# A change to a kernel

A Trainium2 kernel in raw Bass. Each change is traced through the code before it is run; then its result is given, and at the end why.

## The inputs

From the reference program:

~~~python
D_MODEL = 1024
BATCH = 1
SEQ = 1024
DEPTH = 2
HEAD_DIM = 64
GRID_W = 64
RMS_EPS = 1e-6
NEG = -1e30
A_HEADS = 8
B_HEADS = 8
DILATED_BRANCHES = ((128, 1), (512, 4), (2048, 16))
WIN_BLOCK = 128
NA_ROWS = 8
NA_COLS = 16
C_HEADS = 16
Q_LORA = 384
KV_LORA = 128
QK_NOPE = 64
QK_ROPE = 32
V_DIM = 64
ROPE_THETA = 10000.0
Q_BLOCK = 128
T5_BUCKETS = 32
T5_MAX_DIST = 1024
T5_HEADS = max(A_HEADS, C_HEADS)
D_FF = -(-8 * D_MODEL // (3 * 256)) * 256
N_EVEN = (DEPTH + 1) // 2
N_ODD = DEPTH // 2
kernel_name = "hybrid_dilated_natten_mla_encoder"
_drawn_inputs = setup_inputs
def setup_inputs(seed: int = 0) -> dict:
    key = jax.random.key(seed)
    ks = jax.random.split(key, 20)
    f32 = jnp.float32
    def w(k, shape, fan_in):
        return jax.random.normal(k, shape, f32) * (fan_in ** -0.5)
    def gain(k, shape):
        return 1.0 + 0.01 * jax.random.normal(k, shape, f32)
    mix_a_b = (A_HEADS + B_HEADS) * HEAD_DIM
    return {
        "x": jax.random.normal(ks[0], (BATCH, SEQ, D_MODEL), f32),
        "t5_table": 0.1 * jax.random.normal(ks[1], (T5_BUCKETS, T5_HEADS), f32),
        "attn_norm": gain(ks[2], (DEPTH, D_MODEL)),
        "ffn_norm": gain(ks[3], (DEPTH, D_MODEL)),
        "even_w_in": w(ks[4], (N_EVEN, D_MODEL, 3 * mix_a_b), D_MODEL),
        "na_rpb": 0.1 * jax.random.normal(ks[5], (N_EVEN, B_HEADS, 2 * NA_ROWS - 1, 2 * NA_COLS - 1), f32),
        "even_w_out": w(ks[6], (N_EVEN, mix_a_b, D_MODEL), mix_a_b),
        "odd_w_in": w(ks[7], (N_ODD, D_MODEL, Q_LORA + KV_LORA + QK_ROPE), D_MODEL),
        "mla_q_norm": gain(ks[8], (N_ODD, Q_LORA)),
        "mla_w_uq": w(ks[9], (N_ODD, Q_LORA, C_HEADS * (QK_NOPE + QK_ROPE)), Q_LORA),
        "mla_kv_norm": gain(ks[10], (N_ODD, KV_LORA)),
        "mla_w_uk": w(ks[11], (N_ODD, KV_LORA, C_HEADS * QK_NOPE), KV_LORA),
        "mla_w_uv": w(ks[12], (N_ODD, KV_LORA, C_HEADS * V_DIM), KV_LORA),
        "odd_w_out": w(ks[13], (N_ODD, C_HEADS * V_DIM, D_MODEL), C_HEADS * V_DIM),
        "ffn_w_gate": w(ks[14], (DEPTH, D_MODEL, D_FF), D_MODEL),
        "ffn_w_up": w(ks[15], (DEPTH, D_MODEL, D_FF), D_MODEL),
        "ffn_w_down": w(ks[16], (DEPTH, D_FF, D_MODEL), D_FF),
        "final_norm": gain(ks[17], (D_MODEL,)),
    }
def setup_inputs(seed=0):
    import zlib
    import numpy as np
    out = dict(_drawn_inputs(seed))
    spreads = {}
    factors = {'t5_table': 4.676,
     'attn_norm': 8.0,
     'ffn_norm': 5.646,
     'na_rpb': 4.706,
     'mla_q_norm': 8.0,
     'mla_kv_norm': 8.0,
     'final_norm': 5.748}
    for name, (base, spread) in spreads.items():
        noise = np.random.default_rng([zlib.crc32(name.encode()), seed]).standard_normal(out[name].shape)
        drawn = base * np.exp(spread * noise) if base else spread * noise
        out[name] = __import__('jax').numpy.asarray(drawn.astype(out[name].dtype))
    for name, factor in factors.items():
        out[name] = (out[name] * factor).astype(out[name].dtype)
    return out
~~~

## The kernel

This version passes the check below. Parts that the changes do not touch are left out, as marked.

~~~python
from contextlib import ExitStack
import concourse.bass as bass
from concourse import mybir
F32 = mybir.dt.float32
F32R = mybir.dt.float32r
ALU = mybir.AluOpType
ACT = mybir.ActivationFunctionType
P = 128
SEQ = 1024
DM = 1024
KT = DM // P
HALF = SEQ // 2
QB = SEQ // P
HD = 64
# ... lines 15 to 17 left out
A_COLS = 3 * 8 * HD
QT, KVT, ROPE = 3, 1, 32
# ... lines 20 to 22 left out
GRID = 64
NROW = 14
PADW = 128
BIG = 3.0e38
TW = SEQ + SEQ - P
REL = 2 * SEQ
# ... lines 29 to 37 left out
ONEHOT, T5E, VREL, PADT = 0, 2 * SEQ, 4 * SEQ, 6 * SEQ
# ... lines 39 to 41 left out
BLOCKS = {"gate": (4, 5, 0, 1), "up": (0, 1, 2, 3), "down": (2, 3, 4, 5)}
UNITS = 18
FIRST_RESULTS = ((0, 0), (1, 0), (0, 1), (1, 1))
LO, HI = 0, 1
# ... lines 46 to 63 left out
PROJ = {"st0": 8, "st1": 8, "whi": 16, "ws": 16, "sc": 16, "xa": 16,
        "xr0": 2, "xr1": 3, "xr2": 3, "ol0": 3, "ol1": 3, "ol2": 1, "ol3": 1, "eh": 7, "el": 7, "nh": 1, "nl": 1}
LOOP = {"sb0": 2, "sb1": 2, "sb2": 2, "sb3": 2, "sb4": 2, "sb5": 2, "whi": UNITS, "ws": UNITS, "sm": 8, "pu": 14,
        "post": 14, "pc": 2, "sl": 4, "pr": 4, "ah": 4, "al": 4, "dn": 16, "xa": 16}
FFN = times(NFF - 1, LOOP)
for _k, _v in (("sb0", 3), ("sb1", 3), ("sb2", 4), ("sb3", 4), ("sb4", 3), ("sb5", 3), ("whi", 20), ("ws", 20),
# ... lines 70 to 77 stand in the diff
    ("ffn_0", FFN),
    ("norm_a1", {**NORM, "nh": 16, "nl": 16, "pk": 1}),
    ("latent", {"lw0": 1, "lw1": 1, "lw2": 1, "lw3": 1, "lw4": 1, "whi": 5, "ws": 5, "lt": 10, "raw": 10, "sq": 8,
                "sqm": 4, "ms": 4, "sr": 4, "rr": 4, "nt": 8, "nh": 8, "nl": 8, "cs": 5, "rp": 8, "kr_hi": 2,
                "kr_lo": 2}),
    ("attn_c", {"st0": 8 * PAIRS, "whi": 2 * PAIRS, "ws": 2 * PAIRS, "sw": QT * PAIRS}),
# ... lines 84 to 98 left out
def at(phase, sem, n, it=0, per=0):
    unit = 16 if sem in DMAS else 1
    v = (BASE[phase].get(sem, 0) + n) * unit
    assert v > 0
    return v if per == 0 else it * (per * unit) + v
def filler_even(t):
    pair, x = (t - 5) // NSTEP + 1, (t - 5) % NSTEP
    if t >= 5 and pair < PAIRS and x < 12 and x % 2 == 0:
        return pair, x // 2, 1
    return None
# ... lines 109 to 114 left out
def filler_c(t):
    pair, x = t // NSTEP + 1, t % NSTEP
# ... lines 117 to 127 stand in the diff
    return 4 * PAIRS + 4 * pair + PLAIN_C.index(n) + 1
def kept_c(pair, n):
    return 4 * PAIRS + 6 * pair + (ORDER_C if pair else (0, 1, 2, 4, 3, 5)).index(n) + 1
# ... lines 131 to 139 left out
def build(nc, x, t5, gains, w_even, rpb, w_even_out, w_odd, w_uq, w_uk, w_uv, w_odd_out, w_gate, w_up,
          w_down, eye, flip, onehot, cos, sin, mask_b, out):
    ctx = ExitStack()
    with ctx:
        def sb(name, shape, dt):
            return ctx.enter_context(nc.sbuf_tensor(name, shape, dt))
        xT = sb("xT", [P, KT * SEQ], F32)
        row = sb("row", [P, SEQ], F32)
        rstd = sb("rstd", [P, SEQ], F32)
        eye_t = sb("eye_t", [P, P], F32)
        flip_t = sb("flip_t", [P, P], F32)
        ones = sb("ones", [P, P], F32)
        gain = sb("gain", [P, 44], F32)
# ... lines 153 to 156 left out
        with ExitStack() as shared:
            def sh(name, shape, dt):
                return shared.enter_context(nc.sbuf_tensor(name, shape, dt))
# ... lines 160 to 172 left out
        hT = sb("hT", [P, 2, KT, SEQ], F32R)
        W = sb("W", [P, 2, 2, KT * P], F32R)
        with nc.sbuf_tensor("xin", [P, KT, SEQ], F32) as xin:
            pass
        kq = sb("kq", [P, 9, SEQ], F32R)
        vv = sb("vv", [P, QB, 2, P], F32R)
# ... lines 179 to 184 stand in the diff
        cos_t = stage[:, 1, :]
        def score(t):
            return xT[:, t % NSB * SEQ:(t % NSB + 1) * SEQ]
        def table(h):
            return xT[:, TB_0 + h % 2 * TW:TB_0 + (h % 2 + 1) * TW]
        psS = [ctx.enter_context(nc.psum_tensor(f"psS{b}", [P, SEQ], F32)) for b in range(2)]
        psD_all = ctx.enter_context(nc.psum_tensor("psD", [P, 4 * HALF], F32))
        psD = [psD_all[:, b * HALF:(b + 1) * HALF] for b in range(4)]
        psT, ps_o, ps_p = psD[0:2], psD[2], psD[3]
# ... lines 194 to 218 left out
        rel_c = nc.dram_tensor("rel_c", (16, REL), F32, kind="Internal").ap()
        offs = nc.dram_tensor("offs", (8 * 15, PADW), F32, kind="Internal").ap()
# ... lines 221 to 228 stand in the diff
                                  for j in range(1, KT)]
        def plain(eng):
            eng.sem_inc(S["passed"], 1)
        def wslot(w, s):
            return W[:, w, s, :] if w < 2 else kq[:, s, :]
        def even_w(pair, c, s):
            return pt[:, s * SEQ:(s + 1) * SEQ] if pair == 0 and c == 2 else W[:, (3 * pair + c) % 2, s, :]
# ... lines 236 to 254 left out
        def c_buffer(pair, n):
            if pair == 0 and n < 3:
                o = (SEQ, TB_0 + TW, 2 * SEQ)[n]
                return xT[:, o:o + SEQ].rearrange("p (s t) -> p s t", s=2).bitcast(F32R), "ev2"
            if pair == 0 and n == 3:
                return hT[:, :, QT, 0:HALF], "ev2"
# ... lines 261 to 274 stand in the diff
            return times_r[B11][:, d, s, :]
        def square_place(h, j):
            if j == 0:
                return rstd[:, h * HALF:(h + 1) * HALF]
# ... lines 279 to 287 left out
        def latent_of(s, k, h):
            return hT[:, s, k, h * HALF:(h + 1) * HALF] if k < QT else kq[:, 6 + s, h * HALF:(h + 1) * HALF]
        UNIT_C = ((3, 1), (3, 0), (0, 0), (1, 0), (2, 0), (0, 1), (1, 1), (2, 1))
        root_place = [block_t[:, b, :] for b in (2, 3, 2, 3)]
        latent_squares = [block_t[:, b, :] for b in (4, 5, 0, 1, 4, 0, 1, 4)]
        latent_temps = [psD[b] for b in (2, 2, 2, 1, 2, 2, 1, 2)]
# ... lines 294 to 305 stand in the diff
                pair, c = n // 3, n % 3
                if n >= 2:
                    sp.wait_ge(S["ws"], at("even", "ws", 2 * (n - 1)))
                col = pair // 4 * A_COLS + (8 * HD, 0, 16 * HD)[c] + pair % 4 * P
                sp.dma_start(stage[:, n % 2, :].rearrange("p (k c) -> p k c", k=KT),
                             w_even[:, col:col + P].rearrange("(k p) c -> p k c", p=P)).then_inc(S[f"st{n % 2}"], 16)
            def rel_table(rel, t0, h, head):
                if h >= 2:
                    sp.wait_ge(S["biased"], t0 + QB * (h - 1))
                src = bass.AP(tensor=rel.tensor, offset=head * REL, ap=[[1, P], [1, TW]])
                sp.dma_start(table(h), src).then_inc(S[f"tb{h % 2}"], 16)
            def offsets(head):
                if head:
                    sp.wait_ge(S["b_tab"], 2 * head)
                for d in range(2):
                    src = bass.AP(tensor=offs.tensor, offset=(head * 15 + d) * PADW,
# ... lines 322 to 344 left out
            def drain_loads(ph, t0, step, w, src, done):
# ... lines 346 to 352 left out
                if step == 9:
                    early_heads(ph, t0, (6,), ("scored", t0 + TILES - QB))
                    sp.wait_ge(S["biased"], t0 + TILES - QB)
                    if t0 == 0:
                        sp.wait_ge(S["b_tab"], 2 * QB)
# ... lines 358 to 362 left out
                if step == NSTEP + 1:
                    sp.wait_ge(S["biased"], t0 + TILES)
# ... lines 365 to 371 stand in the diff
                    if 2 * pair + e >= 3:
                        sp.wait_ge(S["scored"], QB * (2 * pair + e - 2))
                    rows = slice(e * HD, (e + 1) * HD)
                    if c == 0:
                        for d in range(2):
                            sp.dma_start(kh[d * HD:(d + 1) * HD, cols].bitcast(F32), b[rows, 0, :].bitcast(F32)).then_inc(sem, 16)
                            sp.dma_start(kl[d * HD:(d + 1) * HD, cols].bitcast(F32), b[rows, 1, :].bitcast(F32)).then_inc(sem, 16)
# ... lines 379 to 394 stand in the diff
                pair, step = t // NSTEP, t % NSTEP
                if t >= 6 and t % 2 == 0:
                    store_head(0, (t - 6) // 2)
                if t and filler_even(t - 1) and filler_even(t - 1)[2] and filler_even(t - 1)[1] < 4:
                    move_even(*filler_even(t - 1)[0:2])
# ... lines 400 to 416 left out
            def gate_up_blocks(ph, layer, part, it, o, free):
                w = (w_gate if part == "gate" else w_up)[layer]
                for j, f, kh in ((0, 0, 0), (1, 1, 0), (3, 1, 1), (2, 0, 1)):
# ... lines 420 to 423 left out
                    src = w[kh * HALF:(kh + 1) * HALF, bass.ds(c, P)].rearrange("(k p) c -> p k c", p=P)
# ... lines 425 to 538 left out
            for u in range(2 * KT):
                j, h = u % KT, 1 - u // KT
                sp.wait_ge(S["nt"], at("last", "nt", u + 1))
                o = j * SEQ + h * HALF
                sp.dma_start(out[:, o:o + HALF], xT[:, o:o + HALF]).then_inc(S[f"yo{u % 2}"], 16)
            for b in range(2):
                sp.wait_ge(S[f"yo{b}"], at("last", f"yo{b}", 8))
        @block.gpsimd
# ... lines 547 to 556 stand in the diff
                pool.wait_ge(S["whi"], at(ph, "whi", 2 * n + half + 1))
                pool.tensor_tensor(lo[:, c], stage[:, b, c], hi[:, c].bitcast(F32), ALU.subtract)\
                    .then_inc(S["ws"], 1)
            def even_split(n, half):
                if half == 0:
                    pool.wait_ge(S[f"st{n % 2}"], at("even", f"st{n % 2}", n // 2 + 1))
                    if n >= 3:
                        pool.wait_ge(S["prod"], max(6, 2 * (n - 1)))
# ... lines 565 to 584 left out
            def head_lo(ph, j):
                pool.wait_ge(S["eh"], at(ph, "eh", j + 1))
                lo = hT[:, 1, j, :]
# ... lines 588 to 615 left out
                pool.tensor_tensor(lo, src, hi.bitcast(F32), ALU.subtract).then_inc(S["ws"], 1)
# ... lines 617 to 651 left out
            def add_squares(ph, part):
                h = 1 - part
                for j in range(1, KT - 1):
                    pool.wait_ge(S["sq"], at(ph, "sq", KT * part + j + 1))
                    if j > 1:
                        pool.wait_ge(S["sqm"], at(ph, "sqm", 6 * part + j - 1))
                    pool.tensor_tensor(square_place(h, 0), square_place(h, 0), square_place(h, j), ALU.add)\
                        .then_inc(S["sqm"], 1)
            def column_of_latents(n):
                c = SPLIT_C[n]
                b, cols = (0, 2, 4, 2, 0)[n], KT * (P if c < 4 else ROPE)
                src = block_t[:, b:b + 2, :].rearrange("p b c -> p (b c)")[:, 0:cols]
# ... lines 664 to 668 left out
                pool.tensor_copy(latent_w(c, 0), src).then_inc(S["whi"], 1)
                pool.wait_ge(S["whi"], at("latent", "whi", n + 1))
                pool.tensor_tensor(latent_w(c, 1), src, latent_w(c, 0).bitcast(F32), ALU.subtract).then_inc(S["ws"], 1)
            def add_latents(h):
                for j in (1, 2):
                    pool.wait_ge(S["sq"], at("latent", "sq", 3 + 3 * h + j))
                    if j == 2:
# ... lines 676 to 687 stand in the diff
                    drain_splits("proj_0", 0, step, 6 * PAIRS)
# ... lines 689 to 692 left out
            add_squares("norm_a1", 0)
# ... lines 694 to 718 left out
        def _(pe):
            def h_of(s, k, h):
                return hT[:, s, k, h * HALF:(h + 1) * HALF]
            def mean_of_part(ph, part, to):
                h = 1 - part
                if part:
                    pe.wait_ge(S["sr"], at(ph, "sr", 1))
                pe.wait_ge(S["sqm"], at(ph, "sqm", 6 * (part + 1)))
# ... lines 727 to 749 stand in the diff
                    pe.wait_ge(S["biased"], t0 + t - 1)
                q0 = t % QB * P
                ops = operands(t // QB)
                for c in range(0, nk, HALF):
                    w = min(HALF, nk - c)
                    for n, (q, k) in enumerate(ops):
                        mm = pe.matmul(psS[t % 2][:, c:c + w], q[:, q0:q0 + P], k[:, k0 + c:k0 + c + w],
                                       start=n == 0, stop=n == len(ops) - 1)
                mm.then_inc(S["scored"], 1)
            def turn_scores(t0, t, window):
                nt = window(t)[1] // P
                cut = (nt + 1) // 2
                pe.wait_ge(S["normed"], t0 + t + 1)
                for b, (j0, j1) in enumerate(((0, cut), (cut, nt))):
                    if t:
                        pe.wait_ge(S["p_lo"], 2 * (t0 + t - 1) + b + 1)
                    for j in range(j0, j1):
                        mm = pe.transpose(psT[b][:, (j - j0) * P:(j - j0 + 1) * P], score(t)[:, j * P:(j + 1) * P],
                                          flip_t[:, :])
                    mm.then_inc(S["turned"], 1)
            def values(t0, g, window):
# ... lines 771 to 777 left out
                units = slice(a, a + 2) if b == a + 1 else slice(a, None, -2)
                n = 0
                for j in range(nk // P):
                    for s in range(2):
                        mm = pe.matmul(blocks(ps_o[:, 0:256]), vv[:, k0 // P + j, g // 4 % 2, :],
# ... lines 783 to 785 left out
            def turn_v(t0, pair, h):
# ... lines 787 to 792 left out
                for j in range(4):
                    o = h * HALF + j * P
                    mm = pe.transpose(ps_p[:, j * P:(j + 1) * P], row[:, o:o + P], eye_t[:, :])
                mm.then_inc(S["v_turn"], 1)
            def even_product(pair, n, part):
                c, h = n // 2, n % 2
                if part == 0:
                    pe.wait_ge(S["ws"], at("even", "ws", 2 * (3 * pair + c) + 2))
                    if pair:
                        if n == 0:
                            pe.wait_ge(S["v_lo"], 2 * pair)
                        elif n < 5:
# ... lines 805 to 818 stand in the diff
                    mm = pe.matmul(o, lo[:, w], h_of(0, k, h), start=False, stop=k == KT - 1)
                if part:
                    mm.then_inc(S["prod"], 1)
# ... lines 822 to 824 left out
            def column(ph, t0, q, k0, k1):
# ... lines 826 to 836 left out
                for k in range(k0, k1):
                    if q == 0 and k < EARLY:
                        pe.wait_ge(S["el"], at(ph, "el", k + 1))
                    if q == 0 and k == EARLY:
                        pe.wait_ge(S["nl"], at(ph, "nl", 1))
                    w = slice(k * P, (k + 1) * P)
                    pe.matmul(o, column_w(q, 0)[:, w], h_of(0, k, h), start=k == 0, stop=False)
                    pe.matmul(o, column_w(q, 0)[:, w], h_of(1, k, h), start=False, stop=False)
                    mm = pe.matmul(o, column_w(q, 1)[:, w], h_of(0, k, h), start=False, stop=k == KT - 1)
                if k1 == KT:
                    mm.then_inc(S["sc"], 1)
# ... lines 848 to 856 stand in the diff
                    turn_scores(0, t - 2, window_even)
                if t + 1 < TILES:
                    nxt = (t + 1) // NSTEP
# ... lines 860 to 871 stand in the diff
                    turn_v(0, pair, step - 2)
                if filler_even(t):
                    for part in range(2):
                        even_product(*filler_even(t)[0:2], part)
# ... lines 876 to 889 left out
            def first_step(ph, norm):
                pe.wait_ge(S["nl"], at(norm, "nl", 8))
                for u in range(16):
# ... lines 893 to 895 left out
                    if kh == 0:
                        if h == 0 and i == 2:
                            pe.wait_ge(S["xa"], at(norm, "xa", 0))
                        if h == 1:
                            sem = "pr" if i % 2 else "sl"
                            pe.wait_ge(S[sem], at(ph, sem, (2 if i == 1 else 1) if i % 2 else i // 2 + 1))
                    for k in range(KT // 2):
                        if u in (8, 9):
                            pe.wait_ge(S["nl"], at(norm, "nl", 8 + 4 * kh + k + 1))
                        mm = multiply(first_banks[part][e], u, k, plain_operand(4 * kh, h), kh == 0, kh == 1)
# ... lines 906 to 1099 left out
            ffn("ffn_1", "norm_f1")
            last_down("ffn_1", "last")
# ... lines 1102 to 1111 stand in the diff
                sc.wait_ge(S["xa"], at(ff, "xa", n + 1, NFF - 1, 16))
                if 5 <= j < KT - 1:
                    sc.wait_ge(S["sqm"], at(ph, "sqm", 6 * part + j - 4))
                elif part and j in (1, 2):
# ... lines 1116 to 1127 left out
            def square_half(ph, j, h):
# ... lines 1129 to 1133 left out
                to = rstd[:, h * HALF:(h + 1) * HALF] if j == 0 else sums[:, j % 2, :]
# ... lines 1135 to 1139 left out
            def keep_tile(ph, j, h):
                sc.wait_ge(S["nt"], at(ph, "nt", KT * h + j + 1))
                sc.activation(kept_row(j, h), psD[j % 2], ACT.Copy).then_inc(S["cp"], 1)
                sc.activation(times_r[plain_operand(j, h)][:, j % 4, HI, :], psD[j % 2], ACT.Copy).then_inc(S["nh"], 1)
            def keep_sums_hi(ph, k):
                for n, (i, b) in enumerate(((T1, psD[0]), (T2, psD[1]), (T4, psD[3]))):
                    sc.wait_ge(S["tt"], at(ph, "tt", 4 * k + (2, 4, 4)[n]))
                    sc.activation(times_r[i][:, k, HI, :], b, ACT.Copy).then_inc(S["nh"], 1)
            def keep_last_hi(ph, ff):
# ... lines 1149 to 1177 stand in the diff
                sc.activation(s, s, ACT.Exp, bias=mneg[:, t % 4:t % 4 + 1], scale=-1.0,
                              accum_out=den[:, t % 4:t % 4 + 1]).then_inc(S["exped"], 1)
            def keep_p_hi(t0, t, window):
                nt = window(t)[1] // P
                cut = (nt + 1) // 2
# ... lines 1183 to 1193 left out
            def keep_v_row(t0, pair, h, bank):
                n = t0 // 8 + 2 * pair + h
                if pair:
                    sc.wait_ge(S["v_turn"], n - 1)
                sc.activation(row[:, h * HALF:(h + 1) * HALF], bank, ACT.Copy).then_inc(S["v_row"], 1)
            def keep_v_hi(t0, pair, h):
                n = t0 // 8 + 2 * pair + h
                sc.wait_ge(S["v_turn"], n + 1)
                if t0 or pair:
                    sc.wait_ge(S["pv"], t0 // 2 + 8 * pair)
                sc.activation(vv[:, 4 * h:4 * h + 4, :, 0:HD],
# ... lines 1205 to 1218 stand in the diff
                    sc.activation(flipped(to), blocks(o), ACT.Copy, scale=HD ** -0.5).then_inc(S["ev_hi"], 1)
            def head_hi(ph, j):
# ... lines 1221 to 1236 stand in the diff
                    exp_scores(0, t, window_even)
                if pair == PAIRS - 1 and 5 <= step < 12:
                    head_hi("proj_0", step - 5)
            def last_head(ph, t0, src):
# ... lines 1241 to 1243 left out
                sc.dma_start(hT[:, 1, j, :].bitcast(F32), heads[j * P:(j + 1) * P, :]).then_inc(S["ol3"], 16)
# ... lines 1245 to 1415 left out
        def _(ve):
            def add_squares(j):
                ve.wait_ge(S["a_sq"], j + 1)
# ... lines 1419 to 1455 stand in the diff
                if j > 1:
                    ve.wait_ge(S["sqm"], at(ph, "sqm", 7 * h + j - 1))
                ve.tensor_tensor(acc, acc, sums[:, j % 2, :], ALU.add).then_inc(S["sqm"], 1)
            def reciprocal_half(ph, h):
                ve.wait_ge(S["sr"], at(ph, "sr", h + 1))
                ve.reciprocal(psD[2], rstd[:, h * HALF:(h + 1) * HALF]).then_inc(S["rr"], 1)
                ve.wait_ge(S["rr"], at(ph, "rr", h + 1))
# ... lines 1463 to 1505 left out
            def norm_and_first_step(ph, ff, g):
# ... lines 1507 to 1523 left out
                act_lo_first(ff, 2)
                last_lo(ph)
# ... lines 1526 to 1534 stand in the diff
                if t % QB == 0 and wide:
                    n = h // 2 + 1 + (4 if t0 else 0)
# ... lines 1537 to 1540 left out
                ve.tensor_tensor_reduce(score(t)[:, 0:nk], psS[t % 2][:, 0:nk], table(h)[:, off:off + nk], -1.0, BIG,
                                        ALU.add, ALU.min, mneg[:, t % 4:t % 4 + 1]).then_inc(S["biased"], 1)
# ... lines 1543 to 1547 left out
            def keep_p_lo(t0, t, window):
                nt = window(t)[1] // P
# ... lines 1550 to 1554 left out
            def sum_o(t0, g):
# ... lines 1556 to 1558 left out
                ve.tensor_tensor(o_out[:, g % 2, :], ps_o[0:HD, 0:256], o_lo[:, :], ALU.add).then_inc(S["o_sum"], 1)
            def keep_v_lo(t0, pair, h):
                ve.wait_ge(S["v_hi"], t0 // 8 + 2 * pair + h + 1)
                v = vv[:, 4 * h:4 * h + 4, :, :]
                ve.tensor_tensor(v[:, :, :, HD:P], ps_p[:, :].rearrange("p (k e d) -> p k e d", k=4, e=2),
# ... lines 1564 to 1570 stand in the diff
                else:
# ... lines 1572 to 1591 stand in the diff
                if step in (3, 4) and pair < PAIRS:
# ... lines 1593 to 1602 stand in the diff
                    reciprocals(0, t)
# ... lines 1604 to 1607 left out
            def proj(ph, nf, g):
                j = EARLY
                ve.wait_ge(S["nh"], at(ph, "nh", 1))
# ... lines 1611 to 1632 left out
            def weight_sums(ph, part, it, q, counts, before, o, which):
                a11, a21, a12, a22 = (block_t[:, n, :] for n in BLOCKS[part])
                s1, s2 = sums[:, 0, :], sums[:, 1, :]
                for n in which:
                    for j in ((1, 3), (0,), (), (2,))[n]:
                        sem = f"sb{BLOCKS[part][j]}"
# ... lines 1639 to 1817 left out
                    ve.tensor_tensor(b[:, 1, :], o, b[:, 0, :].bitcast(F32), ALU.subtract).then_inc(S["ev_lo"], 1)
# ... lines 1819 to 1860 left out
def shape_tables(np):
# ... lines 1862 to 1868 left out
    seen = (n <= 64) * 1 + ((n <= 256) & (n % 4 == 0)) + ((n <= SEQ) & (n % 16 == 0))
# ... lines 1870 to 1874 left out
    mask = np.zeros((P, NROW + 1, GRID), np.float32)
    for p in range(P):
        dr, qc = 1 - p // GRID, GRID - 1 - p % GRID
        c0 = min(max(qc - 8, 0), GRID - 16)
        col = np.full(GRID, -1e30, np.float32)
        col[c0:c0 + 16] = 0.0
        mask[p, 0] = col
        for r in range(NROW):
            if -4 <= r - 6 - dr <= 3:
                mask[p, 1 + r] = col
# ... lines 1885 to 1891 stand in the diff
    import concourse.bacc as _bacc
    from concourse import mybir as _mybir
    from concourse.bass_utils import run_bass_kernel_spmd as _run
    gains = _np.concatenate([_np.asarray(g).reshape(-1, P) for g in
# ... lines 1896 to 1912 left out
~~~

## The check

Each version is built for the chip and then run in the instruction-level simulator with its race detector on. The run must end, and the outputs must be finite and agree with the reference within bounds. A version can fail by a data race, a semaphore race, a deadlock, NaN or inf, wrong values, a read of memory that it has not written, or a refusal by the build. The simulator fills memory that was never written with NaN and refuses most reads of bytes that still belong to an earlier tile. The race detector takes semaphore waits and drains, with what follows from them, as order. Queue order serves between TensorE's matmuls and transposes, except in the row-tile case below; on another engine it does not order a compute instruction's write after an earlier compute instruction's read, whatever the distance. It also counts as data races, when nothing orders them, two engines on one PSUM bank and 32-partition quadrant, reads included; two matmuls from different row tiles of one tiling mode into one bank and quadrant; and two Pool instructions in which different Q7 cores both read or both write the same 16 partitions, the cores being counted from each operand's start partition. A wait on an engine's compute instruction covers its earlier compute instructions. Most reads of SBUF or PSUM bytes last written under another tensor's name are refused, padding included.

## Change 1, to the kernel above

~~~diff
--- before.py
+++ after.py
@@ -70,8 +70,8 @@
                ("pu", 16), ("sl", 4), ("pr", 4), ("ah", 4), ("al", 4), ("dn", 16), ("xa", 16)):
     FFN[_k] += _v
 PHASES = [
-    ("load", {"tv": 2, "tc": 6}),
-    ("norm_a0", {"sr": 2, "rr": 2, "nt": 16, "nh": 16, "nl": 16}),
+    ("load", {"tv": 1, "tc": 2}),
+    ("norm_a0", {"sr": 2, "rr": 2, "nh": 8, "nl": 8}),
     ("even", {"st0": 12, "st1": 12, "whi": 48, "ws": 48}),
     ("proj_0", PROJ),
     ("norm_f0", NORM_F),
@@ -117,11 +117,11 @@
     if t >= 0 and pair < PAIRS and x in STEPS_C:
         return pair, STEPS_C[x]
     return None
-FIRST_EVEN, KEPT_EVEN = (0, 2, 4, 1, 3, 5), (0, 2, 1, 3)
+ROWS_B = (2, 11)
 def done_even(pair, n):
-    return 6 * pair + (n if pair else FIRST_EVEN.index(n)) + 1
+    return 6 * pair + n + 1
 def kept_even(pair, n):
-    return 4 * pair + (n if pair else KEPT_EVEN.index(n)) + 1
+    return 4 * pair + n + 1
 def done_c(pair, n):
     return 6 * PAIRS + 8 * pair + (ORDER_C if pair else FIRST_ORDER_C).index(n) + 1
 def left_c(pair, n):
@@ -179,6 +179,7 @@
         pt = sb("pt", [P, 6 * SEQ], F32R)
         split_x = sb("split_x", [P, 2, HALF], F32R)
         o_lo = sb("o_lo", [HD, 256], F32)
+        mask_t = sb("mask_t", [P, 1 + ROWS_B[1] - ROWS_B[0], GRID], F32)
         o_out = sb("o_out", [HD, 2, 256], F32)
         x3 = xT[:, :].rearrange("p (j t) -> p j t", j=KT)
         PT = pt[:, :].rearrange("p (s k u q) -> p s k u q", s=2, k=QB, u=3)
@@ -221,8 +222,8 @@
         names = sorted({k for _, d in PHASES for k in d}
                        | {"scored", "biased", "exped", "recip", "normed", "turned", "p_hi", "p_lo", "pv", "o_lo", "o_sum",
                           "od0", "od1", "prod", "ev_hi", "ev_lo", "ev0", "ev1", "r_rot", "r_lo", "kr_in", "kr0", "ev2", "ev3", "ev4", "v_row",
-                          "v_turn", "v_hi", "v_lo", "tb0", "tb1", "offs_in", "mask_in", "b_tab"}
-                       | {"const", "setup", "passed", "scr", "toh", "rpb_in", "a_sq", "a_add", "a_ms"}
+                          "v_turn", "v_hi", "v_lo", "tb0", "tb1", "offs_in", "mask_in", "b_tab", "b_row", "e_m"}
+                       | {"const", "gains_in", "setup", "passed", "scr", "toh", "rpb_in", "a_sq", "a_add", "a_ms"}
                        | {f"xl{j}" for j in range(KT)})
         S = {k: ctx.enter_context(nc.semaphore("s_" + k)) for k in names}
         squares = [rstd[:, :]] + [(split_x[:, :, :].rearrange("p s t -> p (s t)").bitcast(F32), row[:, :])[j % 2]
@@ -261,14 +262,16 @@
             if n in FIRST_C or pair == 0:
                 return split_x[:, :, :], "ev0"
             return row2, "ev1"
-        def split_buf(n):
+        def split_buf(pair, n):
+            if pair == 0 and n == 2:
+                return xT[:, SEQ:2 * SEQ].rearrange("p (s t) -> p s t", s=2).bitcast(F32R)
             return row2 if n in (1, 3) else split_x[:, :, :]
         def window_even(t):
             return a_window(t % QB) if t < TILES // 2 else b_window(t % QB)
         def window_c(t):
             return a_window(t % QB)
         def even_bank(pair, n):
-            return (psS[n // 2][:, n % 2 * HALF:(n % 2 + 1) * HALF] if n < 4 else psD[n - 4]) if pair == 0 else ps_p
+            return psD[(0, 1, 2, 3, 0, 1)[n]] if pair == 0 else ps_p
         def c_bank(pair, n):
             return ps_p if pair else first_c_banks[n]
         def last_unit(d, s):
@@ -294,12 +297,12 @@
         block = ctx.enter_context(nc.Block())
         @block.sync
         def _(sp):
-            for j in range(KT):
+            def load_x(j):
                 sp.dma_start(xin[:, j, :], x[:, j * SEQ:(j + 1) * SEQ]).then_inc(S[f"xl{j}"], 16)
             def tables():
                 sp.wait_ge(S["rpb_in"], 16)
                 sp.dma_start(offs[:, :], xT[0:120, PADT:PADT + PADW]).then_inc(S["scr"], 16)
-                sp.wait_ge(S["tc"], at("load", "tc", 6))
+                sp.wait_ge(S["tc"], at("load", "tc", 2))
                 sp.dma_start(rel_a[:, :], xT[0:8, VREL:VREL + REL]).then_inc(S["scr"], 16)
                 sp.dma_start(rel_c[:, :], xT[32:48, VREL:VREL + REL]).then_inc(S["scr"], 16)
             def even_weights(n):
@@ -365,7 +368,7 @@
                     early_x(ph, src, 1, (4, 5, 6))
             def move_even(pair, n):
                 c, h = n // 2, n % 2
-                cols, b, sem = slice(h * HALF, (h + 1) * HALF), split_buf(n), S[f"ev{n % 2}"]
+                cols, b, sem = slice(h * HALF, (h + 1) * HALF), split_buf(pair, n), S[f"ev{n % 2}"]
                 sp.wait_ge(S["ev_lo"], kept_even(pair, n))
                 for e in range(2):
                     q, kh, kl = even_ops(2 * pair + e)
@@ -379,16 +382,20 @@
                     else:
                         sp.dma_start(q[0:HD, cols].bitcast(F32), b[rows, 0, :].bitcast(F32)).then_inc(sem, 16)
                         sp.dma_start(q[HD:P, cols].bitcast(F32), b[rows, 1, :].bitcast(F32)).then_inc(sem, 16)
-            for n in range(3):
-                even_weights(n)
+            even_weights(0)
+            load_x(0)
+            load_x(1)
+            even_weights(1)
+            for j in range(2, KT):
+                load_x(j)
+            even_weights(2)
             tables()
+            sp.dma_start(mask_t[:, :, :], mask_b.rearrange("p (r c) -> p r c", c=GRID)).then_inc(S["mask_in"], 16)
             sp.wait_ge(S["scr"], 48)
             rel_table(rel_a, 0, 0, 0)
+            for n in range(4):
+                move_even(0, n)
             rel_table(rel_a, 0, 1, 1)
-            for n in KEPT_EVEN:
-                move_even(0, n)
-            sp.wait_ge(S["nl"], at("norm_a0", "nl", 16))
-            sp.dma_start(rstd[:, 0:(NROW + 1) * GRID], mask_b[:, :]).then_inc(S["mask_in"], 16)
             even_weights(3)
             even_weights(4)
             for t in range(TILES + 6):
@@ -547,10 +554,13 @@
         def _(pool):
             for k, v in PRIME.items():
                 pool.sem_inc(S[k], v * (16 if k in DMAS else 1))
-            pool.memset(xT[0:33, T5E:T5E + 16], 1.0).then_inc(S["setup"], 1)
+            pool.memset(xT[0:33, T5E:T5E + 48], 0.0).then_inc(S["setup"], 1)
             pool.memset(xT[0:120, PADT:PADT + PADW], 0.0).then_inc(S["setup"], 1)
             pool.memset(ones[:, :], 1.0).then_inc(S["setup"], 1)
             pool.memset(eps[:, :], EPS).then_inc(S["setup"], 1)
+            pool.wait_ge(S["setup"], 4)
+            pool.memset(xT[32:33, T5E:T5E + 8], 1.0).then_inc(S["setup"], 1)
+            pool.wait_ge(S["setup"], 5)
             def half_split(ph, n, half, hi, lo, b):
                 c = slice(half * HALF, (half + 1) * HALF)
                 pool.tensor_copy(hi[:, c], stage[:, b, c]).then_inc(S["whi"], 1)
@@ -676,12 +686,19 @@
                         pool.wait_ge(S["sqm"], at("latent", "sqm", 2 * h + 1))
                     pool.tensor_tensor(latent_squares[2], latent_squares[2], latent_squares[2 + j], ALU.add)\
                         .then_inc(S["sqm"], 1)
+            def masked_rows(h):
+                pool.wait_ge(S["biased"], QB * (h - 1))
+                o = table(h)[:, NROW * GRID:2 * NROW * GRID]
+                pool.memset(o[:, 0:ROWS_B[0] * GRID], -1e30).then_inc(S["b_row"], 1)
+                pool.memset(o[:, ROWS_B[1] * GRID:], -1e30).then_inc(S["b_row"], 1)
             for n in range(3):
                 even_split(n, 0)
                 even_split(n, 1)
             for t in range(TILES):
                 pair, step = t // NSTEP, t % NSTEP
                 normalise(0, t, window_even)
+                if pair == 3 and step == QB or pair == 4 and step == 0:
+                    masked_rows(2 * pair + step // QB + 1)
                 if pair < PAIRS - 1 and step in (1, 2, 3, 4, 9, 10):
                     even_split(3 * pair + 3 + (0, 0, 1, 1, 2, 2)[(1, 2, 3, 4, 9, 10).index(step)], (step + 1) % 2)
                 if pair == PAIRS - 1:
@@ -727,23 +744,12 @@
                 pe.wait_ge(S["sq"], at(ph, "sq", KT * (part + 1)))
                 pe.matmul(to, ones[:, :], square_place(h, 0), start=True, stop=False)
                 pe.matmul(to, ones[:, :], square_place(h, KT - 1), start=False, stop=True).then_inc(S["ms"], 1)
-            pe.wait_ge(S["toh"], 32)
-            pe.wait_ge(S["setup"], 4)
+            pe.wait_ge(S["toh"], 48)
+            pe.wait_ge(S["setup"], 5)
             for c in range(4):
-                mm = pe.matmul(psS[c // 2][0:8, (c % 2) * HALF:(c % 2 + 1) * HALF],
-                               xT[0:33, T5E:T5E + 8], xT[0:33, ONEHOT + c * HALF:ONEHOT + (c + 1) * HALF],
-                               start=True, stop=True)
+                mm = pe.matmul(psS[c // 2][0:48, (c % 2) * HALF:(c % 2 + 1) * HALF], xT[0:33, T5E:T5E + 48],
+                               xT[0:33, ONEHOT + c * HALF:ONEHOT + (c + 1) * HALF], start=True, stop=True)
             mm.then_inc(S["tv"], 1)
-            pe.wait_ge(S["a_add"], KT - 1)
-            for h in range(2):
-                pe.matmul(psD[h][:, :], ones[:, :], rstd[:, h * HALF:(h + 1) * HALF], start=True, stop=True)\
-                    .then_inc(S["a_ms"], 1)
-            pe.wait_ge(S["tc"], at("load", "tc", 2))
-            for c in range(4):
-                mm = pe.matmul(psS[c // 2][0:16, (c % 2) * HALF:(c % 2 + 1) * HALF], xT[0:32, T5E:T5E + 16],
-                               xT[0:32, ONEHOT + c * HALF:ONEHOT + (c + 1) * HALF], start=True, stop=True)
-            mm.then_inc(S["tv"], 1)
-            pe.wait_ge(S["const"], 48)
             def scores(t0, t, window, operands):
                 k0, nk, _ = window(t)
                 if t >= 2:
@@ -805,14 +811,10 @@
                             pe.wait_ge(S["ev_lo"], 4 * pair + n)
                         else:
                             pe.wait_ge(S["v_row"], 2 * pair + 1)
-                    elif n < 4:
-                        pe.wait_ge(S["tc"], at("load", "tc", 6))
                     else:
-                        pe.wait_ge(S["sr"], at("norm_a0", "sr", 2))
+                        pe.wait_ge(S["ev_lo"], n - 3)
                 o, hi, lo = even_bank(pair, n), even_w(pair, c, 0), even_w(pair, c, 1)
                 for k in range(4 * part, 4 * part + 4):
-                    if pair == 0 and c == 0:
-                        pe.wait_ge(S["nl"], at("norm_a0", "nl", KT * h + k + 1))
                     w = slice(k * P, (k + 1) * P)
                     pe.matmul(o, hi[:, w], h_of(0, k, h), start=k == 0, stop=False)
                     pe.matmul(o, hi[:, w], h_of(1, k, h), start=False, stop=False)
@@ -848,9 +850,33 @@
             def drain(ph, t0, t):
                 for q, k0, k1 in DRAIN.get(t, ()):
                     column(ph, t0, q, k0, k1)
-            for n in FIRST_EVEN:
-                even_product(0, n, 0)
-                even_product(0, n, 1)
+            def first_quarter(c, k):
+                if c == 0:
+                    pe.wait_ge(S["nl"], at("norm_a0", "nl", k + 1))
+                if k == 0:
+                    pe.wait_ge(S["ws"], at("even", "ws", 2 * c + 2))
+                w, hi, lo = slice(k * P, (k + 1) * P), even_w(0, c, 0), even_w(0, c, 1)
+                for h in range(2):
+                    o = even_bank(0, 2 * c + h)
+                    pe.matmul(o, hi[:, w], h_of(0, k, h), start=k == 0, stop=False)
+                    pe.matmul(o, hi[:, w], h_of(1, k, h), start=False, stop=False)
+                    mm = pe.matmul(o, lo[:, w], h_of(0, k, h), start=False, stop=k == KT - 1)
+                    if k == KT - 1:
+                        mm.then_inc(S["prod"], 1)
+            for k in range(KT + 1):
+                if k < KT:
+                    first_quarter(0, k)
+                if k:
+                    first_quarter(1, k - 1)
+                if k == KT - 1:
+                    pe.wait_ge(S["tc"], at("load", "tc", 2))
+                    pe.wait_ge(S["a_add"], KT - 1)
+                    for h in range(2):
+                        pe.matmul(psS[0][:, h * HALF:(h + 1) * HALF], ones[:, :], rstd[:, h * HALF:(h + 1) * HALF],
+                                  start=True, stop=True).then_inc(S["a_ms"], 1)
+            pe.wait_ge(S["const"], 32)
+            for part in range(2):
+                even_product(0, 4, part)
             for t in range(-1, TILES + 3):
                 pair, step = t // NSTEP, t % NSTEP
                 if 2 <= t < TILES + 2:
@@ -860,12 +886,16 @@
                     if (t + 1) % NSTEP == 0:
                         pe.wait_ge(S["ev0"], 16 * 12 * (nxt + 1))
                         pe.wait_ge(S["ev1"], 16 * (12 * nxt + 8))
-                    elif t == 0:
-                        pe.wait_ge(S["ev_lo"], 4)
-                        pe.wait_ge(S["v_row"], 2)
                     elif (t + 1) % NSTEP == 4:
                         pe.wait_ge(S["ev1"], 16 * 12 * (nxt + 1))
+                    if t < 0:
+                        pe.wait_ge(S["sr"], at("norm_a0", "sr", 2))
                     scores(0, t + 1, window_even, even_operands)
+                if t == 0:
+                    for part in range(2):
+                        even_product(0, 5, part)
+                if t == 1:
+                    pe.wait_ge(S["v_row"], 2)
                 if t >= 4 and t % 2 == 0:
                     values(0, (t - 4) // 2, window_even)
                 if step in (2, 3) and 0 <= pair < PAIRS:
@@ -1102,10 +1132,6 @@
             mean_of_part("last", 1, psD[1])
         @block.scalar
         def _(sc):
-            def keep_hi(ph, u, j, h):
-                sc.wait_ge(S["nt"], at(ph, "nt", u + 1))
-                sc.activation(hT[:, 0, j, h * HALF:(h + 1) * HALF], psD[2 + u % 2][:, :], ACT.Copy)\
-                    .then_inc(S["nh"], 1)
             def squares_of_last(ph, ff, n):
                 part, j = n // KT, n % KT
                 h = 1 - part
@@ -1149,29 +1175,25 @@
                 sc.wait_ge(S["pu"], at(ff, "pu", 15))
                 for k in range(KT // 2):
                     sc.activation(times_r[T3][:, k, HI, :], mid[:, k, :], ACT.Copy).then_inc(S["nh"], 1)
-            sc.wait_ge(S["setup"], 4)
+            sc.wait_ge(S["setup"], 5)
+            sc.dma_start(gain[:, :], gains[:, :]).then_inc(S["gains_in"], 16)
             sc.dma_start(xT[0:33, ONEHOT:ONEHOT + REL], onehot[:, :]).then_inc(S["toh"], 16)
-            sc.dma_start(xT[0:32, T5E:T5E + 16], t5[:, :]).then_inc(S["toh"], 16)
+            sc.dma_start(xT[0:32, T5E:T5E + 8], t5[:, 0:8]).then_inc(S["toh"], 16)
+            sc.dma_start(xT[0:32, T5E + 32:T5E + 48], t5[:, :]).then_inc(S["toh"], 16)
             sc.dma_start(xT[0:120, PADT + 48:PADT + 79], rpb[:, :]).then_inc(S["rpb_in"], 16)
-            sc.dma_start(gain[:, :], gains[:, :]).then_inc(S["const"], 16)
             sc.dma_start(flip_t[:, :], flip[:, :]).then_inc(S["const"], 16)
             sc.dma_start(eye_t[:, :], eye[:, :]).then_inc(S["const"], 16)
+            sc.wait_ge(S["gains_in"], 16)
             for j in range(KT):
                 sc.wait_ge(S[f"xl{j}"], 16)
+                sc.activation(hT[:, 0, j, :], xin[:, j, :], ACT.Copy, scale=gain[:, j:j + 1]).then_inc(S["nh"], 1)
                 if j >= 3:
                     sc.wait_ge(S["a_add"], j - 2)
                 sc.activation(squares[j], xin[:, j, :], ACT.Square).then_inc(S["a_sq"], 1)
             for h in range(2):
                 sc.wait_ge(S["a_ms"], h + 1)
-                sc.activation(rstd[:, h * HALF:(h + 1) * HALF], psD[h][:, :], ACT.Sqrt,
+                sc.activation(rstd[:, h * HALF:(h + 1) * HALF], psS[0][:, h * HALF:(h + 1) * HALF], ACT.Sqrt,
                               bias=eps[:, 0:1], scale=1.0 / DM).then_inc(S["sr"], 1)
-            sc.wait_ge(S["tv"], 2)
-            for c in range(4):
-                sc.activation(xT[32:48, VREL + c * HALF:VREL + (c + 1) * HALF],
-                              psS[c // 2][0:16, (c % 2) * HALF:(c % 2 + 1) * HALF], ACT.Copy).then_inc(S["tc"], 1)
-            for h in range(2):
-                for j in range(KT):
-                    keep_hi("norm_a0", KT * h + j, j, h)
             def exp_scores(t0, t, window):
                 sc.wait_ge(S["biased"], t0 + t + 1)
                 s = score(t)[:, 0:window(t)[1]]
@@ -1205,14 +1227,11 @@
                               ps_p[:, :].rearrange("p (k e d) -> p k e d", k=4, e=2), ACT.Copy).then_inc(S["v_hi"], 1)
             def even_evict(pair, n):
                 c, h = n // 2, n % 2
-                cols, o = slice(h * HALF, (h + 1) * HALF), even_bank(pair, n)
-                sc.wait_ge(S["prod"], done_even(pair, n))
-                if c == 2:
-                    sc.wait_ge(S["ev1"], 16 * 12 * (pair + 1))
-                    keep_v_row(0, pair, h, o)
-                    return
-                sc.wait_ge(S[f"ev{h}"], 16 * (12 * pair + (8 if c else 0)))
-                to = split_buf(n)[:, 0, :]
+                o = even_bank(pair, n)
+                sc.wait_ge(S["e_m"], kept_even(pair, n))
+                if pair or n != 2:
+                    sc.wait_ge(S[f"ev{h}"], 16 * (12 * pair + (8 if c else 0)))
+                to = split_buf(pair, n)[:, 0, :]
                 if c == 0:
                     sc.activation(to, o, ACT.Copy).then_inc(S["ev_hi"], 1)
                 else:
@@ -1221,16 +1240,16 @@
                 sem, n = ("ol0", 3) if j < 3 else ("ol1", 3) if j < 6 else ("ol2", 1)
                 sc.wait_ge(S[sem], at(ph, sem, n))
                 sc.activation(hT[:, 0, j, :], hT[:, 1, j, :].bitcast(F32), ACT.Copy).then_inc(S["eh"], 1)
-            for n in KEPT_EVEN + (4, 5):
+            for n in range(4):
                 even_evict(0, n)
             for t in range(TILES + 5):
                 pair, step = t // NSTEP, t % NSTEP
-                if t and filler_even(t - 1) and filler_even(t - 1)[2]:
-                    even_evict(*filler_even(t - 1)[0:2])
                 if step in (3, 4) and pair < PAIRS:
                     keep_v_hi(0, pair, step - 3)
                 if 2 <= t < TILES + 2:
                     keep_p_hi(0, t - 2, window_even)
+                if t and filler_even(t - 1) and filler_even(t - 1)[1] < 4:
+                    even_evict(*filler_even(t - 1)[0:2])
                 if t >= 5 and t % 2 == 1:
                     keep_o_lo(0, (t - 5) // 2)
                 if t < TILES:
@@ -1419,37 +1438,25 @@
                 if j > 1:
                     ve.wait_ge(S["a_add"], j - 1)
                 ve.tensor_tensor(rstd[:, :], rstd[:, :], squares[j], ALU.add).then_inc(S["a_add"], 1)
-            for j in range(1, 4):
-                add_squares(j)
-            ve.wait_ge(S["tv"], 1)
-            for b in range(2):
-                ve.tensor_copy(xT[0:8, VREL + b * SEQ:VREL + (b + 1) * SEQ], psS[b][0:8, :])\
-                    .then_inc(S["tc"], 1)
-            for j in range(4, KT):
-                add_squares(j)
+            def first_lo(j):
+                ve.wait_ge(S["nh"], at("norm_a0", "nh", j + 1))
+                ve.scalar_tensor_tensor(hT[:, 1, j, :], xin[:, j, :], gain[:, j:j + 1], hT[:, 0, j, :].bitcast(F32),
+                                        ALU.mult, ALU.subtract).then_inc(S["nl"], 1)
+            ve.wait_ge(S["gains_in"], 16)
+            for j in range(KT):
+                first_lo(j)
+                if j:
+                    add_squares(j)
+                if j == 2:
+                    ve.wait_ge(S["tv"], 1)
+                    for b in range(2):
+                        ve.tensor_copy(xT[0:48, VREL + b * SEQ:VREL + (b + 1) * SEQ], psS[b][0:48, :])\
+                            .then_inc(S["tc"], 1)
             def reciprocal(ph, n, h):
                 ve.wait_ge(S["sr"], at(ph, "sr", n + 1))
                 r = rstd[:, h * HALF:(h + 1) * HALF]
                 ve.reciprocal(r, r).then_inc(S["rr"], 1)
                 ve.wait_ge(S["rr"], at(ph, "rr", n + 1))
-            def scaled(ph, u, h, src, g):
-                ve.scalar_tensor_tensor(psD[2 + u % 2][:, :], src[:, h * HALF:(h + 1) * HALF],
-                                        gain[:, g:g + 1], rstd[:, h * HALF:(h + 1) * HALF],
-                                        ALU.mult, ALU.mult).then_inc(S["nt"], 1)
-            def keep_lo(ph, u, j, h):
-                c = slice(h * HALF, (h + 1) * HALF)
-                ve.wait_ge(S["nh"], at(ph, "nh", u + 1))
-                ve.tensor_tensor(hT[:, 1, j, c], psD[2 + u % 2][:, :], hT[:, 0, j, c].bitcast(F32),
-                                 ALU.subtract).then_inc(S["nl"], 1)
-            def units(ph, n, u0, h, tiles, g):
-                reciprocal(ph, n, h)
-                for j in range(len(tiles) + 1):
-                    if j < len(tiles):
-                        if u0 + j >= 2:
-                            ve.wait_ge(S["nl"], at(ph, "nl", u0 + j - 1))
-                        scaled(ph, u0 + j, h, tiles[j][0], g + j)
-                    if j >= 1:
-                        keep_lo(ph, u0 + j - 1, tiles[j - 1][1], h)
             def add_half(ph, j, h):
                 acc = rstd[:, h * HALF:(h + 1) * HALF]
                 ve.wait_ge(S["sq"], at(ph, "sq", KT * h + j + 1))
@@ -1526,9 +1533,8 @@
                 weight_sums(ff, "gate", 0, 0, (3, 4), None, 16, (2, 3))
                 gate_first(ff, 3)
                 act_lo_first(ff, 3)
-            ve.wait_ge(S["const"], 48)
             for h in range(2):
-                units("norm_a0", h, KT * h, h, [(xin[:, j, :], j) for j in range(KT)], 0)
+                reciprocal("norm_a0", h, h)
             def bias_scores(t0, t, window, wide):
                 _, nk, off = window(t)
                 h = t // QB
@@ -1564,7 +1570,7 @@
                                  v[:, :, :, 0:HD].bitcast(F32), ALU.subtract).then_inc(S["v_lo"], 1)
             def even_evict(pair, n):
                 c, h = n // 2, n % 2
-                o, b = even_bank(pair, n), split_buf(n)
+                o, b = even_bank(pair, n), split_buf(pair, n)
                 ve.wait_ge(S["ev_hi"], kept_even(pair, n))
                 if c == 0:
                     ve.tensor_tensor(b[:, 1, :], o, b[:, 0, :].bitcast(F32), ALU.subtract).then_inc(S["ev_lo"], 1)
@@ -1572,20 +1578,41 @@
                     ve.scalar_tensor_tensor(flipped(b[:, 1, :]), blocks(o), HD ** -0.5,
                                             flipped(b[:, 0, :]).bitcast(F32), ALU.mult, ALU.subtract)\
                         .then_inc(S["ev_lo"], 1)
+            def even_root(pair, n):
+                h, o = n % 2, even_bank(pair, n)
+                cols = slice(h * HALF, (h + 1) * HALF)
+                ve.wait_ge(S["prod"], done_even(pair, n))
+                if n < 4:
+                    ve.tensor_tensor(o, o, rstd[:, cols], ALU.mult).then_inc(S["e_m"], 1)
+                    return
+                ve.wait_ge(S["ev1"], 16 * 12 * (pair + 1))
+                if pair:
+                    ve.wait_ge(S["v_turn"], 2 * pair + h - 1)
+                ve.tensor_tensor(row[:, cols], o, rstd[:, cols], ALU.mult).then_inc(S["v_row"], 1)
             def build_b(h, part):
                 rows = "p (r c) -> p r c"
                 off = xT[:, OFF_B:OFF_B + NROW * GRID]
                 if part == 0:
                     ve.wait_ge(S["mask_in"], 16)
                     ve.wait_ge(S["offs_in"], 32 * (h - QB + 1))
-                    col = rstd[:, 0:GRID].unsqueeze(1).broadcast_to([P, NROW, GRID])
+                    col = mask_t[:, 0:1, :].broadcast_to([P, NROW, GRID])
                     ve.tensor_tensor(table(h)[:, 0:NROW * GRID].rearrange(rows, c=GRID),
                                      off.rearrange(rows, c=GRID), col, ALU.add).then_inc(S["b_tab"], 1)
                 else:
-                    ve.tensor_tensor(table(h)[:, NROW * GRID:2 * NROW * GRID], off,
-                                     rstd[:, GRID:(NROW + 1) * GRID], ALU.add).then_inc(S["b_tab"], 1)
+                    r = slice(ROWS_B[0] * GRID, ROWS_B[1] * GRID)
+                    ve.tensor_tensor(table(h)[:, NROW * GRID:2 * NROW * GRID][:, r].rearrange(rows, c=GRID),
+                                     off[:, r].rearrange(rows, c=GRID), mask_t[:, 1:, :], ALU.add)\
+                        .then_inc(S["b_tab"], 1)
+                    if h < QB + 2:
+                        ve.wait_ge(S["b_row"], 2 * (h - QB + 1))
                     ve.wait_ge(S["b_tab"], 2 * (h - QB + 1))
-            for n in KEPT_EVEN:
+            for n in range(2):
+                even_root(0, n)
+            for n in range(2):
+                even_evict(0, n)
+            for n in range(2, 4):
+                even_root(0, n)
+            for n in range(2, 4):
                 even_evict(0, n)
             for t in range(TILES + 5):
                 pair, step = t // NSTEP, t % NSTEP
@@ -1593,10 +1620,14 @@
                     keep_v_lo(0, pair, step - 3)
                 if t < TILES:
                     bias_scores(0, t, window_even, t < TILES // 2)
-                if t and filler_even(t - 1) and filler_even(t - 1)[2] and filler_even(t - 1)[1] < 4:
-                    even_evict(*filler_even(t - 1)[0:2])
+                if t < 2:
+                    even_root(0, 4 + t)
+                if t and filler_even(t - 1):
+                    even_root(*filler_even(t - 1)[0:2])
                 if 2 <= t < TILES + 2:
                     keep_p_lo(0, t - 2, window_even)
+                if t and filler_even(t - 1) and filler_even(t - 1)[1] < 4:
+                    even_evict(*filler_even(t - 1)[0:2])
                 if t >= 5 and t % 2 == 1:
                     sum_o(0, (t - 5) // 2)
                 if t < TILES:
@@ -1885,7 +1916,7 @@
             else:
                 mask[p, 1 + r] = -1e30
     return {"eye": eye, "flip": np.ascontiguousarray(eye[::-1]), "onehot": onehot, "cos": cos, "sin": sin,
-            "mask_b": mask.reshape(P, -1)}
+            "mask_b": mask[:, [0, *range(1 + ROWS_B[0], 1 + ROWS_B[1])]].reshape(P, -1)}
 def kernel(x, t5_table, attn_norm, ffn_norm, even_w_in, na_rpb, even_w_out, odd_w_in, mla_q_norm, mla_w_uq,
            mla_kv_norm, mla_w_uk, mla_w_uv, odd_w_out, ffn_w_gate, ffn_w_up, ffn_w_down, final_norm):
     import numpy as _np
~~~

### Trace

1. The diff, in order.
 - PHASES: load becomes tv 1, tc 2; norm_a0 becomes nh 8, nl 8, with no nt.
 - `done_even` and `kept_even` become linear.
 - `mask_t` is added: [128, 10, 64] F32, 2560 bytes per partition.
 - Semaphores b_row, e_m and gains_in are added.
 - `split_buf(0, 2)` moves to xT[:, SEQ:2*SEQ]; `even_bank` for pair 0 moves to psD 0,1,2,3,0,1.
 - SP: load order, mask DMA and moves.
 - Pool: memsets of T5E, and `masked_rows`.
 - PE: one 48-row table product, `first_quarter`, a_ms into psS[0], units 4 and 5 later.
 - ACT: gains DMA, hi split of x times gain, `even_evict`.
 - DVE: `first_lo`, `even_root`, `build_b`, reciprocals.
 - Host mask: columns cut to 10.

2. Algebra. The old hT was x·gain·rstd; the new one is x·gain, and `even_root` multiplies each product by `rstd[:, cols]`. Rstd is per token, tokens lie on the free axis of the product, and the ones-matmul broadcasts it to all partitions. Units 0 to 3 multiply in place in the bank, units 4 and 5 into row. For later pairs rstd must survive the whole even phase. The old mask write into rstd is removed, and `col` now reads mask_t. Scale is sound.

3. Table product. Pool zeroes xT[0:33, T5E:T5E+48], waits setup 4, then writes row 32, columns 0:8, to 1.0 and waits for 5. The start partition is 32. ACT waits for 5 before its DMAs of t5[:, 0:8] into columns 0:8 and t5 into 32:48. Row 32 of columns 32:48 stays 0, so rel_c gets no window bias, as its old 32-row product had none. PE waits toh 48, which is three DMAs of 16. Output rows 8:32 are zeros. DVE copies 48 rows of each psS bank pair into VREL, tc 2. SP reads rows 0:8 and 32:48. The product uses fp32, K=33, M=48, N=512, one bank each. T5E to T5E+48 lies inside 2*SEQ..4*SEQ. The closing line is `sp.wait_ge(S["tc"], at("load", "tc", 2))`.

4. xT overlap. xT is 8192 columns. ONEHOT occupies 0:2048, rows 0:33. `split_buf(0,2)` writes xT[:, 1024:2048]. Does this write race PE's read of onehot? The eviction follows prod 3, which follows the table product on PE; e_m carries that order to ACT, and DVE has it from its own wait on prod. The onehot DMA was awaited by PE through toh 48. Does `score(1)` = xT[:, SEQ:2*SEQ] overwrite it while SP's move reads it? `bias_scores(0,1)` is gated by PE's scored, and the waits before scores at t=-1 include those under `(t + 1) % NSTEP == 0`: ev0 ≥ 192, ev1 ≥ 128. Here nxt is 0. Ev0 counts n=0 and n=2: with c=0, n=0 gives 8 DMAs over two heads (four each) and n=2 gives 4, so 12 in all; ev0 192 means move(0,2) is done. Score(1) follows scored 2, which follows those waits. It closes. The c=1 product needs kept_even order: SP moves n=0,1,2,3 and waits ev_lo n+1; DVE evicts in that order.

5. xin overlaps which tensors? xin is a released [P, 8, 1024] region under kq, vv and following tensors, 32 KiB. kq is 9*4 = 36 KiB, so xin falls within kq alone if allocation is a stack. `even_ops` evidently writes k operands into kq or similar by SP moves. Are moves after the last xin read? xin's readers are ACT hi and square, DVE `first_lo`. The moves wait ev_lo, which follows e_m, prod 1, nl 8 and sr 2 for rstd. ACT's squares precede a_sq, a_add 7, a_ms, sr. All readers are ordered. The mask DMA writes mask_t, placed after split_x and o_lo; new storage beyond xin. `even_w(0, 2)` uses pt, not xin.

6. PSUM. psS[0] first gets the tables; DVE copies out; PE waits tc 2 before a_ms at k=7. Scores(0,0) writes psS[0]; ACT's Sqrt reads psS[0]; closed by the `sr` wait at t<0. Scores(0,1) writes psS[1], copied out under the same tc wait. psD banks 0..3 hold units 0 to 3, each its own bank: psD[b] is one 2 KiB bank. start=True once per bank. Fine. The DVE in-place product reads o and rstd, one PSUM input. 

7. `first_quarter` order: c=0 k=0..7 with c=1 one behind. Prod increments: k=7 of c=0 gives h=0 and h=1 → prod 1, 2; c=1 k=7 gives 3, 4. done_even(0,n)=n+1 agrees. c=1 reads h_of at k−1, already awaited by nl. The a_ms sits between c=0 k=7 and c=1 k=7: at k=7 `first_quarter(1, 6)` runs, then a_ms, then `first_quarter(1, 7)`. ACT's squares do not depend on PE except a_add. No cycle: nl 8 on DVE needs nh 8, and add_squares(7) comes after. DVE waits tv at j=2, which PE issues before `first_quarter`, needing toh and setup only.

8. Squares buffers. `squares[j]` is rstd for 0, then row for odd j and split_x for even j by the `[j % 2]` index. ACT at j≥3 waits a_add j−2, which covers the add of square j−2. a_sq and the DVE waits are kept. For j=1 nothing earlier wrote row. ACT's Sqrt overwrites rstd after a_ms, PE having waited a_add 7. For h=0 Sqrt, the matmul of h=0 read only that half. `reciprocal` waits sr and then rr.

9. even_product(0, 4) goes to psD[0], which held unit 0. PE waits `ev_lo` n−3 = 1: unit 0 evicted by DVE. ACT's read precedes ev_lo through ev_hi. Unit 5 waits ev_lo 2, psD[1]. Row is written by even_root(0,4): `ev1 ≥ 192`. Row2 for units 1, 3 presumably is row; all moves of ev1 are done at 192. Does something gate ev1 192? SP performs move 3 before `rel_table(rel_a, 0, 1, 1)` and unconditionally. Good. In DVE it occurs at t=0, after bias_scores(0,0). Is there a cycle? Scores(0) needs ev0 192 and ev1 128; SP has them after ev_lo 3. Move 3 needs ev_lo 4, in DVE's prelude. No cycle.

10. psD[0:2] are psT, the turn banks. Turn_scores(0,0) runs at t=2 and writes psT[0] and psT[1]. Does even_root finish reading psD[0]/psD[1]? PE waits v_row 2 at t=1, ahead of t=2. Closed. psD[2] is ps_o and psD[3] is ps_p: `turn_v` at step 2 writes ps_p, after unit 3's eviction (ev_lo 4)? v_row 2 covers DVE's earlier work, which includes ev_lo 4. Values at t=4 on ps_o the same.

11. Unit 5 on PE is issued at t=0 after scores(1); even_root(0,5) on DVE at t=1, after bias_scores(0,1). Its result needs prod 6; PE's t=0 wait is ev_lo 2, already met. SP's weights: c=2 uses pt. PE waits ws 6 in part 0 of n=4; and pt is overwritten by P tiles. keep_p_hi(0,0) on ACT at t=2 writes pt; it waits turned, which follows unit 5 on PE. Closed. Pool even_split(3): waits `max(6, 2*(n-1))`=6 prod; the Pool loop does even_split(3) at step 1, after normalise(0,1), which needs exped and recip for t=1. prod 6 is issued at PE t=0. No cycle.

12. Later fillers. PE even_product(pair,n) on ps_p: n=0 waits v_lo, n<5 waits ev_lo 4·pair+n; n=5 waits v_row 2·pair+1. DVE does even_root at t one after the filler; ACT's `even_evict` after keep_p_hi waits e_m; DVE evicts after keep_p_lo. Keep_p_lo waits p_hi, made by ACT before its evict. DVE then waits ev_hi. ACT's evict waits e_m from DVE before keep_p_lo. No cycle. For unit 4, ev_lo count 4·pair+4 holds. Row for pair≥1: v_row now on DVE, waiting v_turn 2·pair+h−1: earlier turn of that half for the previous pair, total 2·pair; h=0 needs 2(pair−1)+1. Right. And ev1 192·(pair+1): row2's moves done, though SP only moves n<4. The row WAR against SP closes.
 ACT's ev waits, `16 * (12 * pair + (8 if c else 0))`, guard split buffers. For pair 0 unit 2, xT is used, skipping ev0.
 For pair 1 unit 0 waits ev0 192.

13. split_x for pair 0 unit 0: square tile readers precede. For unit 1, row2 = row, squares similarly. `store`/o reads unaffected.

14. masked_rows. Pool calls at pair 3 step 8 (NSTEP appears to be 16, PAIRS 4, TILES 128 with 16 heads): t=56, h = 6+1+1 = 8, waits biased 56: heads 0..6 done, table(8)=slot 0 last used by head 6. At pair 4 step 0, t=64: h=9, biased 64. Is pair 4 within TILES? 16 heads × 8 = 128 tiles, yes. Pool writes columns 896:1024 and 896+704=1600:1792, -1e30. `table` is TW=1920 wide. Later heads 10.. reuse the slots with only 2:11 rewritten; nothing else overwrites. DVE waits b_row 2, 4 for h=8, 9. The t=56 Pool call follows normalise(0,56); DVE's build_b(8) needs it. When build_b(8) runs is left out in part; with `biased` 56 earlier than build at late head 7, no cycle shows: normalise(56) needs biased 57, and build_b(8) part 1 would wait for Pool at tile 56, so DVE must not build before tile 56's bias and reciprocal. That call line is omitted. Is PAIRS 4 with fillers `(t - 5) // NSTEP + 1`: yes.

 Does the part-0 `col` of mask apply to the first half, and row range cover all visible rows? The mask is set when -4 ≤ r−6−dr ≤ 3, dr 0 or 1: r from 2 to 10. ROWS_B (2, 11) exactly; remaining rows are -1e30 for all. The old value was off + −1e30, equal in effect. mask host columns: index 0, then 3..11, ten in all; mask_t shape 10×64. 

15. b_tab 2(h−7) counts are unchanged. Does Pool's table write race SP's rel_table DMA of head 6? DVE's bias read it after tb. Closed by biased.

16. SP mask DMA: input mask_b's declared shape must be 640 columns; it derives from the host array. `drain_loads` waits remain. Rstd had been the mask holder; later phases rewrite it after norm. norm_f0 squares write rstd on ACT/DVE after DVE even_root of the last filler. Those lines follow, and products are long done.

17. Precision: hi/lo split of x·gain. ACT rounds to F32R, DVE subtracts with fp32 product. ACT's Copy with a pointer scale, `scale=gain[:, j:j + 1]`: an ACTIVATE takes per-partition scale. gains_in waited by ACT and DVE. Gain readers elsewhere formerly waited const 48; DVE waited gains_in at the start, covering later DVE readers; ACT also waited. PE's const 32 covers flip and eye, used by transposes after. Eye and flip readers are PE. Scores before norm reach x·gain ≈ 8·4, squared products fine in fp32.

18. Space: mask_t adds 2.5 KiB; total cannot be formed, names are left out. Block-wide prints: xT 32, row/rstd 8, hT 64, W 16, kq 36, vv 8, pt 24, stage 8, split_x 4, o's 3 KiB, eye, flip, ones 1.5: about 205 before gain, with a limit near 208 KiB. In bytes: 32768+4096+4096+1536+176+65536+16384+36864+8192+24576+4096+1024+2048 = 201392, stage (two 1024 rows) 8192 gives 209584, mask_t 2560 gives 212144, below about 212,800 by about 700 bytes. Omitted small tensors (eps, mneg, den, others) are unseen; stage, block_t and sums may be carved from the shared region, so the sum is not firm.

19. Forecast. Orders, counts and masks close. The riskiest new access is unit 2's split in xT, overwritten by score(1); `pe.wait_ge(S["ev0"], 16 * 12 * (nxt + 1))` closes it. The residual risk is the SBUF total and the unseen build_b call. A pass is forecast.

Verdict before the run: it passes the check (chance of passing: 70 in 100).

### Result

The version passed the check. It also gave the right result on a Trainium2 chip.

## Why change 1 passed

A near version failed with a data race:

~~~text
RaceCondition: Serialization hazard (Pool instruction with Q7 core 2 writing SBUF partitions 32-47 then Pool instruction with Q7 core 0 writing SBUF partitions 32-47): the earlier instruction is Pool instruction #5 and engine Pool is only synchronized with Pool instructions through #4 when the current instruction issues; two Q7 cores both reading, or both writing, the same 16 SBUF partitions at the same time can corrupt data and hang the Pool engine (seen on trn2 hardware). Make the Pool engine wait for the earlier instruction's completion before it issues the current one.
Earlier instruction:
[cut]
~~~

From that version to this one:

~~~diff
--- before.py
+++ after.py
@@ -556,8 +556,10 @@
                 pool.sem_inc(S[k], v * (16 if k in DMAS else 1))
             pool.memset(xT[0:33, T5E:T5E + 48], 0.0).then_inc(S["setup"], 1)
-            pool.memset(xT[32:33, T5E:T5E + 8], 1.0).then_inc(S["setup"], 1)
             pool.memset(xT[0:120, PADT:PADT + PADW], 0.0).then_inc(S["setup"], 1)
             pool.memset(ones[:, :], 1.0).then_inc(S["setup"], 1)
             pool.memset(eps[:, :], EPS).then_inc(S["setup"], 1)
+            pool.wait_ge(S["setup"], 4)
+            pool.memset(xT[32:33, T5E:T5E + 8], 1.0).then_inc(S["setup"], 1)
+            pool.wait_ge(S["setup"], 5)
             def half_split(ph, n, half, hi, lo, b):
                 c = slice(half * HALF, (half + 1) * HALF)
@@ -1611,7 +1613,6 @@
             for n in range(2, 4):
                 even_root(0, n)
-            even_evict(0, 2)
-            even_root(0, 4)
-            even_evict(0, 3)
+            for n in range(2, 4):
+                even_evict(0, n)
             for t in range(TILES + 5):
                 pair, step = t // NSTEP, t % NSTEP
@@ -1620,6 +1621,6 @@
                 if t < TILES:
                     bias_scores(0, t, window_even, t < TILES // 2)
-                if t == 0:
-                    even_root(0, 5)
+                if t < 2:
+                    even_root(0, 4 + t)
                 if t and filler_even(t - 1):
                     even_root(*filler_even(t - 1)[0:2])
~~~

The easiest place to break is the one-row memset. `pool.memset(xT[0:33, T5E:T5E + 48], 0.0)` starts at partition 0, so its core 2 takes partitions 32-47. `pool.memset(xT[32:33, T5E:T5E + 8], 1.0)` starts at partition 32, so its core 0 takes the same group. Both write. The check's rules and the message decide the case: cores count from each operand's start partition, and two cores writing the same 16 partitions need the Pool engine to wait for completion.

In the near version the one-row memset directly followed the zeroing with no wait. The message names that pattern, core 2 then core 0 on 32-47, with the earlier instruction not yet synchronised. The cut message does not print the code, but the zeroing memset is the only Pool memset before the one-row memset there, and the one-row memset is the only setup memset whose core 0 takes 32-47. The DVE lines of the diff are a separate matter that the message does not report: there `even_root(0, 4)`, which waits for ev1 192, stood before `even_evict(0, 3)`, and by the printed counts move 3 needs the ev_lo 4 of that eviction to bring ev1 to 192.

Here `pool.wait_ge(S["setup"], 4)` stands between them, covering all four full-start memsets; the xT[0:120] memset, whose core 2 also writes 32-47, is among them. `pool.wait_ge(S["setup"], 5)` completes the one-row write before any later Pool instruction whose core 2 takes those partitions. The Trainium skill's GPSIMD page agrees that consecutive Pool instructions are no barrier between cores. PE and ACT also wait for 5 before they touch that block.

The trace in hindsight. The forecast was right, but the core overlap was never tested: step 3 quotes the wait for setup 4 and "The start partition is 32" without counting cores. Steps 4, 9 and 10 close the other main risks. False: step 14, "PAIRS 4", is 8, since st0 12 plus st1 12 is 24 loads, three per pair. Step 17, "Scores before norm reach x·gain", is wrong: `even_root` multiplies by rstd before the moves, so scores are normalised. Steps 12 and 14 rest partly on left-out lines, step 9 on "presumably", and step 18 on an incomplete total. The pass settles that the build fits and that the unseen `build_b` call causes no deadlock.

To carry over. When a Pool instruction is added that starts at a different partition from its neighbours, count the Q7 cores from each operand's start, and look for a completion wait before and after it wherever different cores write the same 16 partitions.
